# A change to a kernel

A Trainium2 kernel in raw Bass. Each change is traced through the code before it is run; then its result is given, and at the end why.

## The inputs

From the reference program:

~~~python
D_MODEL = 1024
BATCH = 1
SEQ = 256
DEPTH = 1
CHUNK = 64
Q_BLOCK = 128
DA_HEADS = 8
DA_HEAD_DIM = 64
SB_HEADS = 16
SB_HEAD_DIM = 64
DA_QK = DA_HEADS * DA_HEAD_DIM
DA_V = DA_HEADS * 2 * DA_HEAD_DIM
SB_W = SB_HEADS * SB_HEAD_DIM
IN_SIZES = (DA_QK, DA_QK, DA_QK, DA_QK, DA_V, SB_W, SB_W, SB_W, D_MODEL, D_MODEL)
IN_COLS = sum(IN_SIZES)
N_EXPERTS = 32
TOP_K = 4
D_EXPERT = D_MODEL
SWIGLU_LIMIT = 7.0
SWIGLU_ALPHA = 1.702
EXPERT_BLOCK = 256
EPS = 1e-6
kernel_name = "hybrid_diffattn_stickbreak_moe_adaln"
_drawn_inputs = setup_inputs
def setup_inputs(seed: int = 0) -> dict:
    key = jax.random.key(seed)
    ks = jax.random.split(key, 24)
    f32 = jnp.float32
    D, E, F = D_MODEL, N_EXPERTS, D_EXPERT
    nrm = lambda k, shape, s: jax.random.normal(k, shape, f32) * s
    return {
        "x": nrm(ks[0], (BATCH, SEQ, D), 1.0),
        "c": nrm(ks[1], (BATCH, D), 1.0),
        "w_ada": nrm(ks[2], (DEPTH, D, 6 * D), 0.5 * D ** -0.5),
        "b_ada": nrm(ks[3], (DEPTH, 6 * D), 0.02),
        "norm1_g": 1.0 + nrm(ks[4], (DEPTH, D), 0.02),
        "w_in": nrm(ks[5], (DEPTH, D, IN_COLS), D ** -0.5),
        "lam_q1": nrm(ks[6], (DEPTH, DA_HEAD_DIM), 0.1),
        "lam_k1": nrm(ks[7], (DEPTH, DA_HEAD_DIM), 0.1),
        "lam_q2": nrm(ks[8], (DEPTH, DA_HEAD_DIM), 0.1),
        "lam_k2": nrm(ks[9], (DEPTH, DA_HEAD_DIM), 0.1),
        "subln_g": 1.0 + nrm(ks[10], (DEPTH, 2 * DA_HEAD_DIM), 0.02),
        "w_pa": nrm(ks[11], (DEPTH, DA_V, D), DA_V ** -0.5),
        "w_pb": nrm(ks[12], (DEPTH, SB_W, D), SB_W ** -0.5),
        "w_o": nrm(ks[13], (DEPTH, D, D), D ** -0.5),
        "norm2_g": 1.0 + nrm(ks[14], (DEPTH, D), 0.02),
        "router_w": nrm(ks[15], (DEPTH, D, E), D ** -0.5),
        "router_b": nrm(ks[16], (DEPTH, E), 0.01),
        "w_gu": nrm(ks[17], (DEPTH, E, D, 2 * F), D ** -0.5),
        "b_gu": nrm(ks[18], (DEPTH, E, 2 * F), 0.02),
        "w_down": nrm(ks[19], (DEPTH, E, F, D), F ** -0.5),
        "b_down": nrm(ks[20], (DEPTH, E, D), 0.02),
        "final_g": 1.0 + nrm(ks[21], (D,), 0.02),
    }
def setup_inputs(seed=0):
    import zlib
    import numpy as np
    out = dict(_drawn_inputs(seed))
    spreads = {}
    factors = {'norm1_g': 3.512,
     'lam_q1': 4.032,
     'lam_k2': 8.0,
     'subln_g': 10.862,
     'b_gu': 8.0,
     'b_down': 34.804,
     'final_g': 20.578,
     'norm2_g': 3.26,
     'router_b': 4.493}
    for name, (base, spread) in spreads.items():
        noise = np.random.default_rng([zlib.crc32(name.encode()), seed]).standard_normal(out[name].shape)
        drawn = base * np.exp(spread * noise) if base else spread * noise
        out[name] = __import__('jax').numpy.asarray(drawn.astype(out[name].dtype))
    for name, factor in factors.items():
        out[name] = (out[name] * factor).astype(out[name].dtype)
    return out
~~~

## The kernel

This version passes the check below. Parts that the changes do not touch are left out, as marked.

~~~python
import math
from contextlib import ExitStack
import concourse.bass as bass
import numpy as np
from concourse import mybir
F32 = mybir.dt.float32
I32 = mybir.dt.int32
ALU = mybir.AluOpType
ACT = mybir.ActivationFunctionType
AX = mybir.AxisListType
P = 128
D = 1024
T = 256
KT = D // P
TT = T // P
DH = 64
DAH, SBH = 8, 16
CHUNKMASK = 64
NE, TOPK = 32, 4
# ... lines 20 to 25 left out
ADA_COLS = 2048
# ... lines 27 to 33 left out
CAP = 64
FCAP = 32
FURTHER_BLOCKS = (T - CAP) // FCAP
# ... lines 37 to 40 left out
class Order:
    def __init__(self, engine, sem):
        self.engine, self.sem, self.base, self.steps = engine, sem, 0, 0
    def then(self, instruction):
        instruction.then_inc(self.sem, 1)
        self.steps += 1
        self.engine.wait_ge(self.sem, self.base + self.steps)
    def start_at(self, base):
        self.base, self.steps = base, 0
def build(nc, x, c, w_ada, b_ada, norm1_g, w_in, lam_q1, lam_k1, lam_q2, lam_k2, subln_g, w_pa, w_pb, w_o,
          norm2_g, router_w, router_b, w_gu, b_gu, w_down, b_down, final_g, out):
    ctx = ExitStack()
    with ctx:
        def sb(name, shape, dt=F32):
            return ctx.enter_context(nc.sbuf_tensor(name, shape, dt))
        def sem(name):
            return ctx.enter_context(nc.semaphore(name))
        gu_ring = sb("gu_ring", [P, 16, 2048])
        down_ring = sb("down_ring", [P, 4, 2048])
# ... lines 60 to 71 left out
        xres = sb("xres", [P, TT, D])
        xn = sb("xn", [P, TT, D])
        scratch = sb("scratch", [P, 5120])
        at = [0]
        def part(n):
# ... lines 77 to 79 left out
        da_s = part(4 * 384).rearrange("p (b m n) -> p b m n", b=2, m=2)
        sb_t = part(2 * 384).rearrange("p (b n) -> p b n", b=2)
# ... lines 82 to 84 left out
        sb_l = part(3 * 384).rearrange("p (b n) -> p b n", b=3)
        sb_a = part(3 * 384).rearrange("p (b n) -> p b n", b=3)
        dist = part(384)
# ... lines 88 to 92 left out
        xT = part(512).rearrange("p (j a s) -> p j a s", j=4, a=2)
        g_sb = part(512).rearrange("p (j a s) -> p j a s", j=4, a=2)
        sig = part(512).rearrange("p (j a s) -> p j a s", j=4, a=2)
        u_sb = part(512).rearrange("p (j a s) -> p j a s", j=4, a=2)
        act_sb = part(512).rearrange("p (j a s) -> p j a s", j=4, a=2)
        x_raw, g_raw, u_raw, y_sb, g2b = part(512), part(512), part(512), part(512), part(512)
        lg, r_a, r_b = (scratch[:, 3072 + 64 * n:3136 + 64 * n].rearrange("p (t e) -> p t e", t=TT)
# ... lines 100 to 111 stand in the diff
        neg_ones, neg_tri = back[:, 0:P], back[:, P:2 * P]
        vec = sb("vec", [P, R_END])
        bgu = sb("bgu", [P, NE, 16])
        mod = sb("mod", [P, 48])
        a1 = sb("a1", [P, KT])
        a2 = sb("a2", [P, KT])
        lam = sb("lam", [P, 4])
        nsub = sb("nsub", [P, 1])
        stat = sb("stat", [P, 8])
        smax = sb("smax", [P, 2, 4])
        ssum = sb("ssum", [P, 2, 4])
        srec = sb("srec", [P, 2, 4])
        osq = sb("osq", [P, 16])
        rw_sb = sb("rw_sb", [P, KT, NE])
        rb_sb = sb("rb_sb", [1, NE])
        shift = sb("shift", [P, NE])
        top8 = sb("top8", [P, TT, 8])
        r1 = sb("r1", [P, TT, NE + 1])
        sel = sb("sel", [P, TT, NE])
# ... lines 131 to 137 stand in the diff
        vt_pairs = xn[0:12, 1, 0:2 * P]
        fgb = xn[:, 0, :]
        bgu_rows = gu_ring[:, 11, 0:512]
        bank = [ctx.enter_context(nc.psum_tensor(f"bank{n}", [P, 512], F32)) for n in range(8)]
        slot_in = [sem(f"slot_in{n}") for n in range(16)]
# ... lines 143 to 217 left out
        passes_ready = sem("passes_ready")
# ... lines 219 to 223 left out
        xraw_ready = sem("xraw_ready")
        takenT_done = sem("takenT_done")
        xTe_ready = sem("xTe_ready")
# ... lines 227 to 232 left out
        act_ready = sem("act_ready")
        back_done = sem("back_done")
        back_ready = sem("back_ready")
# ... lines 236 to 238 left out
        f_onehot = sem("f_onehot")
        f_gated = sem("f_gated")
        f_taken = sem("f_taken")
        f_xraw = sem("f_xraw")
        f_takenT = sem("f_takenT")
        f_xT_ready = sem("f_xT_ready")
        f_gu_done = sem("f_gu_done")
# ... lines 246 to 251 left out
        f_act = sem("f_act")
# ... lines 253 to 255 left out
        f_added = sem("f_added")
        f_own = sem("f_own")
        f_mark = sem("f_mark")
# ... lines 259 to 266 left out
        def wait_group(eng, group, h):
            chunk = 2 * group + h
            eng.wait_ge(slot_in[group_slots(group)[h]], (chunk // 8 + 1) * 16)
        USES = [7] * 4 + [8] * 4 + [0] * 8
# ... lines 271 to 283 stand in the diff
            return 28 + 2 * n
        def turn_pa(half):
            return 36 + half + (2 if half >= 2 else 0)
# ... lines 287 to 292 left out
        def _(sp):
            def load_gu(expert, half, j):
                first = 8 * half + 2 * j
                sp.dma_start(gu_ring[:, first:first + 2, :].rearrange("p r n -> p (r n)"),
                             w_gu[0, bass.ds(expert, 1), j * 2 * P:(j + 1) * 2 * P, :]
                             .rearrange("a (p r) n -> p (a r n)", r=2)).then_inc(slot_in[first], 16)
            def load_down(expert, a):
                sp.dma_start(down_ring[:, 2 * a:2 * a + 2, :].rearrange("p s n -> p (s n)"),
                             w_down[0, bass.ds(expert, 1), a * 4 * P:(a + 1) * 4 * P, :]
                             .rearrange("a (p r) n -> p (a r n)", r=4)).then_inc(down_in[a], 16)
            def load_group_chunk(n, h):
                w, g = GROUPS[n]
                slot = group_slots(n)[h]
                sp.dma_start(group_chunk(n, h), weights[w][0, h * 512:(h + 1) * 512, g * CW:(g + 1) * CW]
                             .rearrange("(k p) n -> p k n", p=P)).then_inc(slot_in[slot], 16)
            weights = {"in": w_in, "pa": w_pa, "pb": w_pb, "o": w_o}
            for a in range(2):
                for kt in range(KT):
                    if (a, kt) == (0, 2):
                        for rows_, src in ((slice(R_C, R_N1), c[0, :].rearrange("(r f) -> r f", f=P)),
# ... lines 313 to 316 left out
                            sp.dma_start(xn[rows_, 0, 0:P], src).then_inc(small_in, 16)
                    sp.dma_start(ada_chunk(kt, a), w_ada[0, kt * P:(kt + 1) * P, 0:ADA_COLS]
# ... lines 319 to 321 left out
            for n, (w, g) in enumerate(GROUPS):
                if n < 2:
                    continue
                if n == len(GROUPS) - 1:
                    sp.wait_ge(sbpv_done, SBH)
                    for half in range(2):
                        sp.dma_start(y_sb[64 * half:64 * half + NE, :], b_down[0, :, half * 512:(half + 1) * 512]
# ... lines 329 to 332 left out
                if n >= 4:
                    former = GROUPS[n - 4]
                    if former[0] == "ada":
                        sp.wait_ge(ada_read, 2 * (former[1] - 4) + 2)
                    else:
                        sp.wait_ge(filled, 2 * FILL[former] + 2)
                if n == 4:
                    sp.dma_start(bgu_rows, b_gu[0, :, :].rearrange("e (x f) -> (e x) f", f=4 * P)).then_inc(bgu_in, 16)
                    sp.dma_start(rw_sb[:].rearrange("p (j r) e -> p j (r e)", r=2),
                                 router_w[0, :, :].rearrange("(j p r) e -> p j (r e)", p=P, r=2)).then_inc(router_in, 16)
                    sp.dma_start(rb_sb[:], router_b[0:1, :]).then_inc(router_in, 16)
                for h in range(2):
                    slot = group_slots(n)[h]
                    if w == "ada":
                        kt, cols = 2 * (g % 4) + h, slice(g // 4 * ADA_COLS, (g // 4 + 1) * ADA_COLS)
                        sp.dma_start(gu_ring[:, slot, :], w_ada[0, kt * P:(kt + 1) * P, cols]).then_inc(slot_in[slot], 16)
                    else:
                        load_group_chunk(n, h)
            for j in range(4):
                if j == 2:
                    sp.wait_ge(merged_ready, 4)
                    for pair in (2, 3):
                        load_gu(1, 1, pair)
                if j < 3:
                    sp.wait_ge(filled, 2 * (len(FILL) - 3 + j))
                else:
                    sp.wait_ge(mixed_done, 4)
                load_gu(0, 0, j)
            sp.wait_ge(x1_ready, 4)
# ... lines 362 to 374 stand in the diff
                load_item_gu(n * 2 + 1, 1)
                load_item_down(n * 2)
# ... lines 377 to 381 left out
            with sp.Fori(TOGETHER // 2 + 1, PAIRS) as n:
# ... lines 383 to 385 left out
            sp.wait_ge(taken_done, NE + 1)
            sp.dma_start(fgb, final_g.partition_broadcast(P)).then_inc(fg_in, 16)
            for tt in range(TT):
                sp.wait_ge(out_ready, tt + 1)
                sp.dma_start(out[0, tt * P:(tt + 1) * P, :], xres[:, tt, :]).then_inc(out_done, 16)
            sp.wait_ge(out_done, 16 * TT)
        @block.gpsimd
        def _(pool):
            own = Order(pool, pool_own)
            def tri(m, fill, keep_when, base, step, channel):
                return nc.gpsimd.affine_select(out=m, in_=m, compare_op=keep_when, fill=fill, base=base,
                                               pattern=[[step, P]], channel_multiplier=channel)
            nc.gpsimd.memset(ones[:], 1.0).then_inc(consts, 1)
            own.then(nc.gpsimd.memset(ident[:], 0.0))
            tri(ident[:], 1.0, ALU.not_equal, 0, -1, 1).then_inc(consts, 1)
            nc.gpsimd.iota(dist[:, 0:128], pattern=[[-1, 128]], base=0, channel_multiplier=1,
                           allow_small_or_imprecise_dtypes=True).then_inc(consts, 1)
            nc.gpsimd.iota(dist[:, 128:384], pattern=[[-1, 256]], base=P, channel_multiplier=1,
# ... lines 404 to 410 stand in the diff
            tri(neg_tri, 0.0, ALU.is_ge, 0, -1, 1).then_inc(consts, 1)
            own.then(nc.gpsimd.memset(before[:], 1.0))
            tri(before[:], 0.0, ALU.is_gt, 0, 1, -1).then_inc(consts, 1)
            def causal(m):
                v = m.rearrange("p (a n) -> p a n", a=3)[:, 0:3:2, :]
                return nc.gpsimd.affine_select(out=v, in_=v, compare_op=ALU.is_gt, fill=0.0, base=0,
                                               pattern=[[0, 2], [1, P]], channel_multiplier=-1)
# ... lines 418 to 425 left out
        def _(act):
            own = Order(act, act_own)
            A = nc.scalar.activation
            for row, a, b in ((R_LQ, lam_q1, lam_q2), (R_LK, lam_k1, lam_k2)):
                act.dma_start(xn[row:row + 1, 0, 0:DH], a[0:1, :]).then_inc(small_in, 16)
                act.dma_start(xn[row:row + 1, 0, DH:P], b[0:1, :]).then_inc(small_in, 16)
# ... lines 432 to 434 left out
            act.dma_start(xres[:, :, :], x[0, :, :].rearrange("(t p) n -> p t n", p=P)).then_inc(x_in, 16)
            nc.scalar.preload_act_table(ACT.Sqrt)
            act.wait_ge(x_in, 16)
            for tt in range(TT):
                A(hT[:, 4 * tt:4 * tt + 4, :], xres[:, tt, :].rearrange("p (k t) -> p k t", k=4), ACT.Square,
                  accum_out=stat[:, tt:tt + 1]).then_inc(sq_done, 1)
            act.wait_ge(ms_ready, 1)
            A(stat[:, 4:6], stat[:, 2:4], ACT.Sqrt).then_inc(root_ready, 1)
            act.wait_ge(lam_done, 1)
            for n in range(2):
                A(lam[:, n:n + 1], bank[(7, 4)[n]][:, 256:257], ACT.Exp).then_inc(lam_exp, 1)
            def copy_rows(part_):
                act.wait_ge(ada_summed, part_)
                A(rows[part_], bank[5][:, :], ACT.Copy).then_inc(rows_ready, 1)
            act.wait_ge(ada_first, 1)
            A(rows[0][:, 0:T], bank[5][:, 0:T], ACT.Copy).then_inc(rows_ready, 1)
# ... lines 451 to 456 left out
            def empty(g, h, turn):
# ... lines 458 to 468 left out
                A(dst, src, ACT.Copy, scale=scale).then_inc(emptied, 1)
            def differential(s):
# ... lines 471 to 479 left out
                if s >= 3:
# ... lines 481 to 484 left out
                    A(da_wT[:, h % 2, :], bank[6][:, 0:384], ACT.Copy).then_inc(wT_ready, 1)
# ... lines 486 to 495 left out
            A(osq[:], osq[:], ACT.Sqrt).then_inc(root_ready, 1)
            nc.scalar.preload_act_table_set("natural_log_exp_and_others")
            def weigh(h):
# ... lines 499 to 501 left out
                A(sb_a[:, h % 3, :], bank[2 + h % 4][:, 0:384], ACT.Exp).then_inc(sbw_ready, 1)
            def log_part(h):
                act.wait_ge(absz_ready, h + 1)
                own.then(A(sb_t[:, h % 2, :], sb_t[:, h % 2, :], ACT.Exp))
                A(sb_t[:, h % 2, :], sb_t[:, h % 2, :], ACT.Ln, bias=1.0).then_inc(ln_ready, 1)
            for s in range(24):
# ... lines 508 to 515 left out
                if s in (7, 9, 11, 13):
                    n = (s - 7) // 2
                    act.wait_ge(oaT_done, n + 1)
                    A(oaT[:, 2 * n:2 * n + 2, :].rearrange("p k t -> p (k t)"), bank[turn_oaT(n) % 2][:, :], ACT.Copy,
                      scale=nsub[:, 0:1]).then_inc(emptied, 1)
                if s == 19:
                    for n in range(2):
                        act.wait_ge(g1b_done, n + 1)
                        A(g1b[:, n * 512:(n + 1) * 512], bank[turn_g1b(n) % 2][:, :], ACT.Copy).then_inc(emptied, 1)
# ... lines 525 to 530 left out
                if s == SBH + 2:
                    act.wait_ge(emptied, EMPTIED_HT + turn_gate(7) + 1)
                    for i in range(2):
                        A(gateT[:, i, :, :], gateT[:, i, :, :], ACT.Sigmoid).then_inc(sigmoid_ready, 1)
            act.wait_ge(g2b_done, 1)
            A(g2b, bank[TURN_G2B % 2][:, :], ACT.Copy).then_inc(emptied, 1)
            for tt in range(TT):
                act.wait_ge(xT_done, 5 + 2 * tt)
                A(x1T[:, 0:4, tt * P:(tt + 1) * P], bank[(2, 0)[tt]][:, :].rearrange("p (k t) -> p k t", k=4), ACT.Copy
                  ).then_inc(x1T_low, 1)
                act.wait_ge(x1_ready, 2 * tt + 2)
                A(xn[:, tt, :], xres[:, tt, :], ACT.Square, accum_out=stat[:, tt:tt + 1]).then_inc(sq_done, 1)
                act.wait_ge(ms_ready, 3 + tt)
                A(stat[:, 4 + tt:5 + tt], stat[:, 2 + tt:3 + tt], ACT.Sqrt).then_inc(root_ready, 1)
            for tt in range(TT):
                act.wait_ge(top_ready, tt + 1)
                A(r_b[:, tt, :], lg[:, tt, :], ACT.Exp, bias=small[:, tt:tt + 1]).then_inc(gexp_ready, 1)
            def copy_back(item):
                act.wait_ge(back_done, item + 2)
                A(back[:], bank[5][:, 0:T], ACT.Copy).then_inc(back_ready, 1)
# ... lines 551 to 554 left out
            def in_blocks(columns):
                return columns.rearrange("s (j p) -> s j p", p=P)
            def copy_taken(item):
# ... lines 558 to 563 stand in the diff
                A(sig, g_sb, ACT.Sigmoid, scale=ALPHA).then_inc(sig_ready, 1)
                act.wait_ge(gu_used, item * 8 + 8)
# ... lines 566 to 577 stand in the diff
            copy_taken(0)
            copy_back(-1)
# ... lines 580 to 586 stand in the diff
                act.wait_ge(given_added, NE * 4 + 2 * tt + 2)
                A(xn[:, 1, :] if tt else scratch[:, 0:D], xres[:, tt, :], ACT.Square, accum_out=stat[:, tt:tt + 1]
                  ).then_inc(sq_done, 1)
                act.wait_ge(ms_ready, 5 + tt)
                A(stat[:, 4 + tt:5 + tt], stat[:, 2 + tt:3 + tt], ACT.Sqrt).then_inc(root_ready, 1)
        @block.vector
        def _(dve):
            own = Order(dve, dve_own)
            V = nc.vector
            def root_mean(n, tiles_done):
                dve.wait_ge(sq_done, 2 * tiles_done)
                V.tensor_scalar(stat[:, 2:4], stat[:, 0:2], 1.0 / D, EPS, ALU.mult, ALU.add).then_inc(ms_ready, 1)
# ... lines 599 to 610 left out
            V.tensor_copy(c_cols, vec[:, R_C:R_C + KT].unsqueeze(2).to_broadcast([P, KT, 32])).then_inc(vec_ready, 1)
# ... lines 612 to 614 left out
            for tt in range(TT):
                V.tensor_scalar(xn[:, tt, :], xres[:, tt, :], stat[:, 6 + tt:7 + tt], None, ALU.mult
# ... lines 617 to 619 left out
            own.then(V.tensor_scalar(lam[:, 2:3], lam[:, 2:3], -LAM_INIT, None, ALU.add))
# ... lines 621 to 624 left out
            def first_norm(a):
# ... lines 626 to 628 left out
                own.then(V.tensor_tensor(of(mod[:, 0:16]), of(bank[7][:, 0:16]), of(vec[:, R_ADA:R_ADA + 16]), ALU.add))
                V.scalar_tensor_tensor(a1[:, 4 * a:4 * a + 4], mod[:, M_SC1 + 4 * a:M_SC1 + 4 * a + 4], 1.0,
                                       vec[:, R_N1 + 4 * a:R_N1 + 4 * a + 4], op0=ALU.add, op1=ALU.mult).then_inc(mod_ready, 1)
# ... lines 632 to 662 left out
            def combine(h):
# ... lines 664 to 670 left out
                dve.wait_ge(dve_own, own.base + own.steps)
# ... lines 672 to 712 left out
            V.tensor_scalar(osq[:], osq[:], 1.0 / (2 * DH), EPS, ALU.mult, ALU.add).then_inc(ms_ready, 1)
# ... lines 714 to 728 left out
            V.tensor_tensor(oav, oav, osq[:].unsqueeze(2).to_broadcast([P, 16, P]), ALU.mult).then_inc(oa_ready, 1)
            for pair in range(SBH // 2 + 2):
# ... lines 731 to 737 left out
                if pair == 0:
                    dve.wait_ge(cols_done, ADA_PARTS + 1)
                    own.then(V.tensor_tensor(mod[:, 16:48], bank[7][:, 16:48], vec[:, R_ADA + 16:R_ADA + 48], ALU.add))
                    V.scalar_tensor_tensor(a2[:], mod[:, M_SC2:M_SC2 + 8], 1.0, vec[:, R_N2:R_N2 + 8],
                                           op0=ALU.add, op1=ALU.mult).then_inc(mod_ready, 1)
# ... lines 743 to 747 left out
                if pair >= 2:
                    dve.wait_ge(sbpv_done, 2 * pair - 2)
                    V.tensor_copy(obT[:, pair - 2, :], bank[6 + pair % 2][:, 0:T]).then_inc(obT_ready, 1)
# ... lines 751 to 766 left out
            for n in range(4):
# ... lines 768 to 772 left out
                V.tensor_tensor(dst, dst, tmp[:, n % 2, :], ALU.add).then_inc(merged_ready, 1)
# ... lines 774 to 776 left out
            V.tensor_tensor(shift[:], shift[:], bank[1][:, KT * NE:(KT + 1) * NE], ALU.add).then_inc(shift_ready, 1)
            dve.wait_ge(shift_ready, 1)
            def route(tt):
# ... lines 780 to 783 left out
                V.tensor_scalar(small[:, tt:tt + 1], top8[:, tt, 0:1], -1.0, None, ALU.mult).then_inc(top_ready, 1)
                fourth = top8[:, tt, TOPK - 1:TOPK]
                own.then(V.tensor_scalar(sel[:, tt, :], lg[:, tt, :], fourth, None, ALU.is_gt))
                own.then(V.tensor_reduce(small[:, 2 + tt:3 + tt], sel[:, tt, :], AX.X, ALU.add))
                own.then(V.tensor_scalar(r_a[:, tt, :], lg[:, tt, :], fourth, None, ALU.is_equal))
                own.then(V.tensor_tensor_scan(r1[:, tt, 0:NE], r_a[:, tt, :], ones[:, 0:NE],
                                              small[:, 2 + tt:3 + tt], op0=ALU.add, op1=ALU.mult))
                own.then(V.scalar_tensor_tensor(r_a[:, tt, :], r1[:, tt, 0:NE], TOPK + 0.5, r_a[:, tt, :],
                                                op0=ALU.is_lt, op1=ALU.mult))
                V.tensor_tensor(sel[:, tt, :], sel[:, tt, :], r_a[:, tt, :], ALU.add).then_inc(sel_ready, 1)
                dve.wait_ge(sel_ready, tt + 1)
            def add_mixed(n):
                tt, cols = n // 2, slice((n % 2) * 512, (n % 2 + 1) * 512)
# ... lines 797 to 799 left out
                own.then(V.tensor_tensor(tmp[:, n % 2, :], bank[(0, 1, 6, 7)[n]][:, :], g1b[:, cols], ALU.mult))
                V.tensor_tensor(xres[:, tt, cols], xres[:, tt, cols], tmp[:, n % 2, :], ALU.add).then_inc(x1_ready, 1)
            def rank(tt):
                dve.wait_ge(rank_done, tt + 1)
                own.then(V.scalar_tensor_tensor(r1[:, tt, 0:NE], bank[2 + tt][:, 0:NE], 1.0, sel[:, tt, :],
                                                op0=ALU.add, op1=ALU.mult))
            def pick_first(tt):
                return V.tensor_scalar(onehot[:, tt, :], iota[:], r1[:, tt, 0:1], None, ALU.is_equal)
            add_mixed(0)
            add_mixed(1)
            for tt in range(TT):
# ... lines 811 to 814 left out
                V.tensor_scalar(stat[:, 2 + tt:3 + tt], stat[:, tt:tt + 1], 1.0 / D, EPS, ALU.mult, ALU.add
# ... lines 816 to 818 left out
                V.tensor_scalar(xn[:, tt, :], xres[:, tt, :], stat[:, 6 + tt:7 + tt], None, ALU.mult
# ... lines 820 to 823 left out
                if tt == 0:
                    add_mixed(3)
                    V.memset(r1[:, :, NE:NE + 1], 0.0)
                    rank(0)
                    pick_first(0).then_inc(first_picked, 1)
# ... lines 829 to 835 stand in the diff
            own.then(V.tensor_tensor(r_b[:], r_b[:], sel[:], ALU.mult))
            own.then(V.tensor_reduce(small[:, 4:6], r_b[:], AX.X, ALU.add))
            own.then(V.reciprocal(small[:, 6:8], small[:, 4:6]))
            V.memset(gated[:], 0.0)
            own.then(V.tensor_tensor(gates[:, :, 0:NE], r_b[:], small[:, 6:8].unsqueeze(2).to_broadcast([P, TT, NE]), ALU.mult))
            own.then(V.tensor_copy(gated[:, :, 0, 0:NE], gates[:, :, 0:NE]))
            V.tensor_copy(gated[:, :, 1, 0:NE], gates[:, :, 0:NE]).then_inc(gated_ready, 1)
            def pick(item):
                for tt in range(TT):
                    last = V.tensor_scalar(onehot[:, tt, :], iota[:], r1[:, tt, bass.ds(item, 1)], None, ALU.is_equal)
# ... lines 846 to 848 left out
            def take(item):
                dve.wait_ge(takenT_done, item + 1)
                own.then(V.tensor_tensor(xT, blocks(6), wide(a2[:, :]), ALU.mult))
                V.tensor_tensor(xT, xT, wide(mod[:, M_SH2:M_SH2 + 8]), ALU.add).then_inc(xTe_ready, 1)
            def blocks(b):
                return bank[b][:, :].rearrange("p (j a s) -> p j a s", j=4, a=2)
            def wide(t):
# ... lines 856 to 862 stand in the diff
            V.tensor_tensor(y_sb, y_sb, g2b, ALU.mult).then_inc(y_ready, 1)
            def add_given(item):
                for n in range(4):
                    tt, half = n // 2, n % 2
                    cols = slice(half * 512, (half + 1) * 512)
# ... lines 868 to 873 stand in the diff
                for tt in range(TT):
                    for a in range(2):
                        last = V.tensor_scalar(gated[:, tt, a, :], iota[:], r1[:, tt, bass.ds(item, 1)],
                                               gates[:, tt, bass.ds(item, 1)], ALU.is_equal, ALU.mult)
                        if 2 * tt + a < 3:
                            own.then(last)
# ... lines 880 to 885 stand in the diff
                dve.wait_ge(gmin_ready, item + 1)
                dve.wait_ge(sig_ready, item + 1)
                own.then(V.tensor_tensor(sig, sig, g_sb, ALU.mult))
                dve.wait_ge(uT_done, item + 1)
                for a in range(2):
                    u, u_bias = u_sb[:, :, a, :], bias[:, 8 + 4 * a:12 + 4 * a].unsqueeze(2).to_broadcast([P, 4, CAP])
                    own.then(V.tensor_tensor(u, blocks(3)[:, :, a, :], u_bias, ALU.add))
# ... lines 893 to 898 stand in the diff
            further_own = Order(dve, f_own)
            FURTHER = 1 + 1 + 1 + 1 + 1
            def further(expert, b, k):
                f = further_own
                dve.wait_ge(f_mark, k + 1)
                f.start_at(k * FURTHER)
                bias = bgu[:, bass.ds(expert, 1), :].rearrange("p e r -> p (e r)")
                def by_rows(t):
                    return t.rearrange("p (a j) -> p j a", a=2).unsqueeze(3).to_broadcast([P, 4, 2, FCAP])
                def by_quarters(t):
                    return t.rearrange("p (q c) -> p c q", c=2).unsqueeze(3).to_broadcast([P, 2, 4, FCAP])
# ... lines 910 to 927 stand in the diff
                f.then(V.tensor_tensor(u, raw[:, :, 2:4, :], by_rows(bias[:, 8:16]), ALU.add))
                f.then(V.tensor_scalar(u, u, LIMIT, -LIMIT, ALU.min, ALU.max))
# ... lines 930 to 936 stand in the diff
                for n in range(4):
# ... lines 938 to 953 stand in the diff
            dve.wait_ge(fg_in, 16)
            for tt in range(TT):
                dve.wait_ge(sq_done, 5 + tt)
                V.tensor_scalar(stat[:, 2 + tt:3 + tt], stat[:, tt:tt + 1], 1.0 / D, EPS, ALU.mult, ALU.add
# ... lines 958 to 961 left out
                V.scalar_tensor_tensor(xres[:, tt, :], xres[:, tt, :], stat[:, 6 + tt:7 + tt], fgb,
                                       op0=ALU.mult, op1=ALU.mult).then_inc(out_ready, 1)
        @block.tensor
        def _(pe):
# ... lines 966 to 968 left out
            nc.tensor.transpose(bank[7][:, 0:R_END], vt, ident[0:R_END, 0:R_END]).then_inc(vecT_done, 1)
            pe.wait_ge(pairs_in, 32)
            for r in range(2):
                last = nc.tensor.transpose(bank[5][:, 12 * r:12 * r + 12], vt_pairs[:, r:2 * P:2], ident[0:12, 0:12])
# ... lines 973 to 978 left out
            def ada_products(kt, chunk):
                for q in range(4):
                    last = M(bank[5][32 * q:32 * q + 32, 0:T], c_cols[:, kt, :], chunk[:, q // 2, q % 2 * T:(q % 2 + 1) * T],
# ... lines 982 to 990 left out
            def ada_columns(part_):
                pe.wait_ge(rows_ready, part_ + 1)
                for q in (0, 2):
                    in_pairs = 4 * part_ + q in (M_SH2 // 4, M_SC2 // 4)
                    for blk in range(4):
                        cols = slice(16 * part_ + 4 * q + blk, 16 * part_ + 4 * q + blk + 5, 4)
                        first = 2 * P * (blk // 2) + blk % 2
# ... lines 998 to 1025 left out
            def project(g, h, b, turn):
# ... lines 1027 to 1039 left out
                cols = slice((2 * h + b) * P, (2 * h + b + 1) * P)
# ... lines 1041 to 1045 left out
            def differential(s):
                if s < DAH:
# ... lines 1048 to 1050 left out
                    for n in range(2):
                        for i in range(2):
                            part = slice(64 * i, 64 * i + 64)
# ... lines 1054 to 1056 left out
                            else:
                                M(bank[2 + i][:, 128:384], q[:, P:T], k, start=True, stop=True).then_inc(scores_done, 1)
# ... lines 1059 to 1066 left out
                if s >= 4:
# ... lines 1068 to 1072 left out
                    cols = slice(h * P, (h + 1) * P)
                    M(dst[:, 0:128], wt[:, 0:P], v_sb[:, 0, 0, cols], start=True, stop=True)
                    M(dst[:, 128:256], wt[:, P:2 * P], v_sb[:, 0, 0, cols], start=True, stop=False)
                    M(dst[:, 128:256], wt[:, 2 * P:3 * P], v_sb[:, 0, 1, cols], start=False, stop=True).then_inc(pv_done, 1)
# ... lines 1077 to 1115 left out
            def heads_z(pair):
# ... lines 1117 to 1123 left out
                for n in range(2):
                    for i in range(2):
                        h, part = 2 * pair + i, slice(64 * i, 64 * i + 64)
# ... lines 1127 to 1140 left out
            def heads_values(pair):
# ... lines 1142 to 1148 left out
                for n in range(2):
                    for i in range(2):
                        h = 2 * pair + i
                        dst = bank[6 + pair % 2][64 * i:64 * i + 64, :]
                        a, cols = sb_a[:, h % 3, :], slice(h * DH, (h + 1) * DH)
# ... lines 1154 to 1229 left out
            def transpose_x1(tt, half, b):
                pe.wait_ge(x1_ready, 2 * tt + half + 1)
                for n in range(4):
                    first = half * 512 + (n // 2) * 2 * P + n % 2
# ... lines 1234 to 1274 left out
            def take(item, tiles=range(TT), early=False):
# ... lines 1276 to 1279 left out
                for tt in tiles:
                    for a in range(2):
                        last = M(bank[4][64 * a:64 * a + 64, :], onehot[:, tt, :], xn[:, tt, a * 512:(a + 1) * 512],
# ... lines 1283 to 1285 left out
            def transposes(b, src):
                for j in range(4):
                    last = nc.tensor.transpose(bank[b][:, j * P:(j + 1) * P], src[:, j * P:(j + 1) * P], ident[:])
                return last
            def take_transposed(item):
                pe.wait_ge(xraw_ready, item + 1)
                transposes(6, x_raw).then_inc(takenT_done, 1)
            def way_back(item):
                pe.wait_ge(gated_ready, item + 2)
                for tt in range(TT):
                    last = nc.tensor.transpose(bank[5][:, tt * P:(tt + 1) * P],
                                               gated[:, tt, :, :].rearrange("p a s -> p (a s)"), ident[:])
                last.then_inc(back_done, 1)
            def give(item):
                pe.wait_ge(y_ready, item + 2)
                pe.wait_ge(back_ready, item + 2)
                for n in range(4):
                    tt, a = n // 2, n % 2
                    rows_ = slice(64 * a, 64 * a + 64)
# ... lines 1305 to 1310 stand in the diff
                        a = f % 2
                        last = M(bank[f // 2][64 * a:64 * a + 64, :], xT[:, kt % 4, kt // 4, :],
                                 gu_ring[:, 8 * half + kt, f * 512:(f + 1) * 512],
# ... lines 1314 to 1318 left out
                for kt in range(KT):
                    if kt % 2 == 0:
                        pe.wait_ge(slot_in[8 * half + kt], fills * 16 + 16 * USES[8 * half + kt])
# ... lines 1322 to 1333 left out
                take(item + 1, (0,))
                pe.wait_ge(raw_ready, item * 2 + 2)
# ... lines 1336 to 1341 stand in the diff
                    if kt % (KT // 2) == 0:
                        pe.wait_ge(act_ready, item * 2 + (1 + 2 * kt // KT))
                    if kt % 4 == 0:
                        pe.wait_ge(down_in[kt // 4], item * 16 + 16)
                    for a in range(2):
                        last = M(bank[7][64 * a:64 * a + 64, :], act_sb[:, kt % 4, kt // 4, :],
                                 down_ring[:, kt // 2, (kt % 2) * D + a * 512:(kt % 2) * D + (a + 1) * 512],
                                 start=kt == 0, stop=kt == KT - 1, skip_group_check=True)
# ... lines 1350 to 1377 stand in the diff
                                 start=kt == 0, stop=kt == KT - 1, skip_group_check=True)
                last.then_inc(f_gu_done, 1)
                pe.wait_ge(f_raw, k + 1)
                transposes(2, g_raw).then_inc(f_guT_done, 1)
                pe.wait_ge(y_ready, expert + 1)
                pe.wait_ge(f_act, k + 1)
                for kt in range(KT):
                    if kt % 4 == 0:
# ... lines 1386 to 1392 stand in the diff
                pe.wait_ge(f_back_ready, k + 1)
                pe.wait_ge(f_y_ready, k + 1)
# ... lines 1395 to 1404 stand in the diff
            for tt in range(TT):
                last = M(bank[0][0:NE, 0:1], sel[:, tt, :], ones[:, 0:1], start=tt == 0, stop=tt == TT - 1)
# ... lines 1407 to 1410 left out
            M(bank[3][0:1, 0:NE], over[:, FURTHER_BLOCKS:FURTHER_BLOCKS + 1], ident[0:NE, 0:NE], start=True, stop=True)
            M(bank[3][0:1, NE:2 * NE], over[:, FURTHER_BLOCKS:FURTHER_BLOCKS + 1], before[0:NE, 0:NE], start=True, stop=True).then_inc(passes_done, 1)
            way_back(-1)
            take_transposed(0)
# ... lines 1415 to 1421 stand in the diff
        "w_o", "norm2_g", "router_w", "router_b", "w_gu", "b_gu", "w_down", "b_down", "final_g"]
def kernel(**inputs):
# ... lines 1424 to 1431 left out
    args.append(nc.dram_tensor("out", (1, T, D), F32, kind="ExternalOutput").ap())
    build(nc, *args)
    return run_bass_kernel_spmd(nc, [arrays], core_ids=[0]).results[0]["out"]
~~~

## The check

Each version is built for the chip and then run in the instruction-level simulator with its race detector on. The run must end, and the outputs must be finite and agree with the reference within bounds. A version can fail by a data race, a semaphore race, a deadlock, NaN or inf, wrong values, a read of memory that it has not written, or a refusal by the build. The simulator fills memory that was never written with NaN and refuses most reads of bytes that still belong to an earlier tile.

## Change 1, to the kernel above

~~~diff
--- before.py
+++ after.py
@@ -100,12 +100,15 @@
                         for n in range(3))
         f_xT = u_sb.rearrange("p j a s -> p (j a s)")[:, 0:KT * FCAP].rearrange("p (c q s) -> p c q s", c=2, q=4)
         f_y = g_raw
-        f_back = u_raw[:, 0:T]
+        f_back, f_x = u_raw[:, 0:T], u_raw[:, T:T + 2 * P]
+        f_act_sb = g_sb[:, :, :, FCAP:2 * FCAP]
         ident = sb("ident", [P, P])
         ones = sb("ones", [P, P])
         before = sb("before", [P, P])
         iota = sb("iota", [P, CAP])
-        pass_start = sb("pass_start", [P, FURTHER_BLOCKS])
+        pass_start = sb("pass_start", [P, FURTHER_BLOCKS + 1])
+        f_pick = sb("f_pick", [P, TT, FCAP])
+        f_gates = sb("f_gates", [P, TT, 2, 2 * FCAP])
         onehot = sb("onehot", [P, TT, CAP])
         gated = sb("gated", [P, TT, 2, CAP])
         back = sb("back", [P, T])
@@ -131,7 +134,7 @@
         gates = sb("gates", [P, TT, NE])
         over = sb("over", [NE, FURTHER_BLOCKS + 1])
         passes_f = sb("passes_f", [1, 2, NE])
-        passes = sb("passes", [1, 2, NE], I32)
+        passes = sb("passes", [1, 3, NE], I32)
         small = sb("small", [P, 8])
         first_of = ident[:, 0:P:32]
         vt = xn[0:R_END, 0, 0:P]
@@ -271,13 +274,17 @@
         def ada_chunk(kt, a):
             chunk = down_ring[:, kt, :] if kt < 4 else gu_ring[:, 7 + kt, :]
             return chunk.rearrange("p (q n) -> p q n", q=2)[:, :, a * CW:(a + 1) * CW]
-        def further_passes(eng, expert, one_pass):
-            count = eng.value_load(passes[0:1, 0, bass.ds(expert, 1)], min_val=0, max_val=FURTHER_BLOCKS)
+        def further_count(eng, expert):
+            return eng.value_load(passes[0:1, 0, bass.ds(expert, 1)], min_val=0, max_val=FURTHER_BLOCKS)
+        def further_passes(eng, expert, count, one_pass):
             with eng.If(count > 0):
                 before_it = eng.value_load(passes[0:1, 1, bass.ds(expert, 1)], min_val=0, max_val=T * TOPK // FCAP)
-                with eng.Fori(0, FURTHER_BLOCKS) as b:
-                    with eng.If(count > b):
-                        one_pass(b, before_it + b)
+                with eng.Fori(0, 2) as part:
+                    with eng.If(count > part * (FURTHER_BLOCKS // 2)):
+                        with eng.Fori(0, FURTHER_BLOCKS // 2) as n:
+                            b = part * (FURTHER_BLOCKS // 2) + n
+                            with eng.If(count > b):
+                                one_pass(b, before_it + b)
         def turn_gate(half):
             return 24 + half + max(0, half - 3)
         def turn_oaT(n):
@@ -362,13 +369,17 @@
             sp.wait_ge(g2b_done, 1)
             load_gu(1, 1, 1)
             def load_item_gu(item, half):
+                passes_made = sp.value_load(passes[0:1, 2, bass.ds(item - 1, 1)], min_val=1, max_val=T * TOPK // FCAP + 1)
                 for j in range(4):
                     sp.wait_ge(gu_used, item * 8 + (2 * j - 14))
+                    if j == 0:
+                        sp.wait_ge(f_gu_done, passes_made)
                     load_gu(item, half, j)
             def load_item_down(item):
                 for a in range(2):
                     sp.wait_ge(down_used, item * 2 + (a - 1))
                     load_down(item, a)
+            sp.wait_ge(passes_ready, 1)
             load_item_gu(2, 0)
             load_item_down(1)
             with sp.Fori(1, TOGETHER // 2) as n:
@@ -404,7 +415,7 @@
                            allow_small_or_imprecise_dtypes=True).then_inc(consts, 1)
             nc.gpsimd.iota(iota[:], pattern=[[1, CAP]], base=1, channel_multiplier=0,
                            allow_small_or_imprecise_dtypes=True).then_inc(consts, 1)
-            nc.gpsimd.iota(pass_start[:], pattern=[[FCAP, FURTHER_BLOCKS]], base=CAP, channel_multiplier=0,
+            nc.gpsimd.iota(pass_start[:], pattern=[[FCAP, FURTHER_BLOCKS + 1]], base=CAP, channel_multiplier=0,
                            allow_small_or_imprecise_dtypes=True).then_inc(consts, 1)
             nc.gpsimd.memset(neg_ones, -1.0).then_inc(consts, 1)
             own.then(nc.gpsimd.memset(neg_tri, -1.0))
@@ -558,6 +569,7 @@
                 act.wait_ge(taken_done, item + 1)
                 A(x_raw.rearrange("s (b r p) -> s b r p", b=2, r=2), by_pairs(bank[4][:, :]), ACT.Copy).then_inc(xraw_ready, 1)
             def expert(item):
+                count = further_count(act, item)
                 act.wait_ge(g_done, item + 1)
                 A(in_blocks(g_raw), by_fours(bank[0][:, :]), ACT.Copy).then_inc(raw_ready, 1)
                 act.wait_ge(gmin_ready, item + 1)
@@ -566,12 +578,13 @@
                 A(in_blocks(u_raw), by_fours(bank[1][:, :]), ACT.Copy).then_inc(raw_ready, 1)
                 copy_taken(item + 1)
                 copy_back(item)
+                further_passes(act, item, count, further)
             def further(b, k):
                 act.wait_ge(f_taken, k + 1)
-                A(in_blocks(x_raw[:, 0:2 * P]), bank[4][:, 0:2 * P].rearrange("s (p r) -> s r p", r=2), ACT.Copy).then_inc(f_xraw, 1)
+                A(in_blocks(f_x), bank[4][:, 0:2 * P].rearrange("s (p r) -> s r p", r=2), ACT.Copy).then_inc(f_xraw, 1)
                 act.wait_ge(f_back_done, k + 1)
                 A(f_back, bank[5][:, 0:T], ACT.Copy).then_inc(f_back_ready, 1)
-                act.wait_ge(f_gu_done, k + 1)
+                act.wait_ge(f_gu_done, k + 2)
                 A(in_blocks(g_raw), by_fours(bank[0][:, :]), ACT.Copy).then_inc(f_raw, 1)
                 act.wait_ge(f_gmin, k + 1)
                 A(sig[:, :, :, 0:FCAP], g_sb[:, :, :, 0:FCAP], ACT.Sigmoid, scale=ALPHA).then_inc(f_sig, 1)
@@ -580,7 +593,6 @@
             act.wait_ge(passes_ready, 1)
             nc.scalar.preload_act_table(ACT.Sigmoid)
             with act.Fori(0, NE) as n:
-                further_passes(act, n, further)
                 expert(n)
             A(small[:, 0:1], stat[:, 4:5], ACT.Sqrt)
             for tt in range(TT):
@@ -829,7 +841,7 @@
             rank(1)
             pick_first(1).then_inc(onehot_ready, 1)
             dve.wait_ge(counts_done, 1)
-            own.then(V.tensor_scalar(over[:, 0:FURTHER_BLOCKS], pass_start[0:NE, :], bank[0][0:NE, 0:1], None, ALU.is_lt))
+            own.then(V.tensor_scalar(over[:, 0:FURTHER_BLOCKS], pass_start[0:NE, 0:FURTHER_BLOCKS], bank[0][0:NE, 0:1], None, ALU.is_lt))
             V.tensor_reduce(over[:, FURTHER_BLOCKS:FURTHER_BLOCKS + 1], over[:, 0:FURTHER_BLOCKS], AX.X, ALU.add
                             ).then_inc(over_ready, 1)
             dve.wait_ge(gexp_ready, 2)
@@ -856,7 +868,8 @@
                 return t.rearrange("p (a j) -> p j a", a=2).unsqueeze(3).to_broadcast([P, 4, 2, CAP])
             dve.wait_ge(passes_done, 1)
             own.then(V.tensor_copy(passes_f[:].rearrange("p a e -> p (a e)"), bank[3][0:1, 0:2 * NE]))
-            V.tensor_copy(passes[:], passes_f[:]).then_inc(passes_ready, 1)
+            V.tensor_scalar(passes[:, 2, :], passes_f[:, 1, :], 1.0, None, ALU.add)
+            V.tensor_copy(passes[:, 0:2, :], passes_f[:]).then_inc(passes_ready, 1)
             take(0)
             dve.wait_ge(bdown_in, 32)
             dve.wait_ge(emptied, EMPTIED_HT + TURN_G2B + 1)
@@ -868,6 +881,15 @@
                     dve.wait_ge(given_done, item * 4 + (n + 5))
                     V.tensor_tensor(xres[:, tt, cols], xres[:, tt, cols], bank[4 + n][:, :], ALU.add
                                     ).then_inc(given_added, 1)
+            def further_pick(expert, first, made):
+                for tt in range(TT):
+                    V.tensor_scalar(f_pick[:, tt, :], iota[:, 0:FCAP], first,
+                                    r1[:, tt, bass.ds(expert, 1)], ALU.add, ALU.is_equal).then_inc(f_onehot, 1)
+                dve.wait_ge(f_onehot, made * 2 + 2)
+                for tt in range(TT):
+                    V.tensor_scalar(f_gates[:, tt, :, :].rearrange("p a (k s) -> p (a k) s", k=2),
+                                    f_pick[:, tt, :].unsqueeze(1).to_broadcast([P, 4, FCAP]),
+                                    gates[:, tt, bass.ds(expert, 1)], None, ALU.mult).then_inc(f_gated, 1)
             def expert(item):
                 bias = bgu[:, bass.ds(item, 1), :].rearrange("p e r -> p (e r)")
                 dve.wait_ge(back_ready, item + 1)
@@ -880,6 +902,9 @@
                 last.then_inc(gated_ready, 1)
                 pick(item + 1)
                 add_given(item - 1)
+                count = further_count(dve, item)
+                before_it = dve.value_load(passes[0:1, 1, bass.ds(item, 1)], min_val=0, max_val=T * TOPK // FCAP)
+                further_pick(item, pass_start[:, 0:1], item + before_it)
                 dve.wait_ge(gT_done, item + 1)
                 own.then(V.tensor_tensor(g_sb, blocks(2), wide(bias[:, 0:8]), ALU.add))
                 V.tensor_scalar(g_sb, g_sb, LIMIT, None, ALU.min).then_inc(gmin_ready, 1)
@@ -893,6 +918,7 @@
                     own.then(V.tensor_scalar(u, u, LIMIT, -LIMIT, ALU.min, ALU.max))
                     V.scalar_tensor_tensor(act_sb[:, :, a, :], u, 1.0, sig[:, :, a, :], op0=ALU.add, op1=ALU.mult
                                            ).then_inc(act_ready, 1)
+                further_passes(dve, item, count, lambda b, k: further(item, b, k))
                 take(item + 1)
                 dve.wait_ge(down_used, item * 2 + 2)
                 V.tensor_tensor(y_sb, bank[7][:, :], g2b, ALU.mult).then_inc(y_ready, 1)
@@ -910,18 +936,11 @@
                 taken = bank[6][:, 0:KT * FCAP].rearrange("p (c q s) -> p c q s", c=2, q=4)
                 raw = bank[2][:, :].rearrange("p (j f s) -> p j f s", j=4, f=4)
                 g, u, sg = g_sb[:, :, :, 0:FCAP], u_sb[:, :, :, 0:FCAP], sig[:, :, :, 0:FCAP]
-                for tt in range(TT):
-                    V.tensor_scalar(onehot[:, tt, 0:FCAP], iota[:, 0:FCAP], pass_start[:, bass.ds(b, 1)],
-                                    r1[:, tt, bass.ds(expert, 1)], ALU.add, ALU.is_equal).then_inc(f_onehot, 1)
-                dve.wait_ge(f_onehot, k * 2 + 2)
-                dve.wait_ge(back_ready, expert + 1)
-                for tt in range(TT):
-                    V.tensor_scalar(gated[:, tt, :, :].rearrange("p a (k s) -> p (a k) s", k=2),
-                                    onehot[:, tt, 0:FCAP].unsqueeze(1).to_broadcast([P, 4, FCAP]),
-                                    gates[:, tt, bass.ds(expert, 1)], None, ALU.mult).then_inc(f_gated, 1)
+                dve.wait_ge(act_ready, expert * 2 + 2)
                 dve.wait_ge(f_takenT, k + 1)
                 f.then(V.tensor_tensor(f_xT, taken, by_quarters(a2[:, :]), ALU.mult))
                 V.tensor_tensor(f_xT, f_xT, by_quarters(mod[:, M_SH2:M_SH2 + 8]), ALU.add).then_inc(f_xT_ready, 1)
+                further_pick(expert, pass_start[:, bass.ds(b + 1, 1)], expert + k + 1)
                 dve.wait_ge(f_guT_done, k + 1)
                 f.then(V.tensor_tensor(g, raw[:, :, 0:2, :], by_rows(bias[:, 0:8]), ALU.add))
                 V.tensor_scalar(g, g, LIMIT, None, ALU.min).then_inc(f_gmin, 1)
@@ -930,7 +949,7 @@
                 dve.wait_ge(f_gmin, k + 1)
                 dve.wait_ge(f_sig, k + 1)
                 f.then(V.tensor_tensor(sg, sg, g, ALU.mult))
-                V.scalar_tensor_tensor(act_sb[:, :, :, 0:FCAP], u, 1.0, sg, op0=ALU.add, op1=ALU.mult).then_inc(f_act, 1)
+                V.scalar_tensor_tensor(f_act_sb, u, 1.0, sg, op0=ALU.add, op1=ALU.mult).then_inc(f_act, 1)
                 assert f.steps == FURTHER
                 dve.wait_ge(f_down_done, k + 1)
                 V.tensor_tensor(f_y, bank[7][:, :], g2b, ALU.mult).then_inc(f_y_ready, 1)
@@ -938,16 +957,16 @@
                     tt, half = n // 2, n % 2
                     cols = slice(half * 512, (half + 1) * 512)
                     dve.wait_ge(f_given, k * 4 + (n + 1))
-                    V.tensor_tensor(xres[:, tt, cols], xres[:, tt, cols], bank[4 + n][:, :], ALU.add).then_inc(f_added, 1)
+                    V.tensor_tensor(xres[:, tt, cols], xres[:, tt, cols], bank[n][:, :], ALU.add).then_inc(f_added, 1)
                 dve.wait_ge(f_added, k * 4 + 4)
                 V.memset(small[:, 7:8], 0.0).then_inc(f_mark, 1)
             PER = 3 + 1 + 1 + 1 + 2 * 2 + 1
             start = own.steps
             dve.wait_ge(passes_ready, 1)
             V.memset(small[:, 7:8], 0.0).then_inc(f_mark, 1)
+            V.memset(small[:, 6:7], 0.0).then_inc(f_gu_done, 1)
             with dve.Fori(0, NE) as n:
                 own.start_at(n * PER + start)
-                further_passes(dve, n, lambda b, k: further(n, b, k))
                 expert(n)
                 assert own.steps == PER
             add_given(NE - 1)
@@ -1305,6 +1324,7 @@
                     M(bank[4 + n][:, :], back[rows_, tt * P:(tt + 1) * P], y_sb[rows_, :], start=True, stop=True
                       ).then_inc(given_done, 1)
             def expert(item, half, fills):
+                count = further_count(pe, item)
                 pe.wait_ge(xTe_ready, item + 1)
                 def gate_up(kt, parts):
                     for f in parts:
@@ -1336,6 +1356,7 @@
                 transposes(3, u_raw).then_inc(uT_done, 1)
                 take(item + 1, (1,))
                 way_back(item)
+                further_passes(pe, item, count, lambda b, k: further(item, half, fills, k))
                 for kt in range(KT):
                     if kt == KT // 2:
                         take_transposed(item + 1)
@@ -1350,28 +1371,27 @@
                     if kt % 4 == 3:
                         last.then_inc(down_used, 1)
             def further(expert, half, fills, k):
-                pe.wait_ge(xTe_ready, expert + 1)
-                pe.wait_ge(back_ready, expert + 1)
-                pe.wait_ge(f_onehot, k * 2 + 2)
+                pe.wait_ge(xraw_ready, expert + 2)
+                pe.wait_ge(f_onehot, (expert + k) * 2 + 2)
                 for tt in range(TT):
                     for q in range(4):
-                        last = M(bank[4][FCAP * q:FCAP * (q + 1), 0:2 * P], onehot[:, tt, 0:FCAP],
+                        last = M(bank[4][FCAP * q:FCAP * (q + 1), 0:2 * P], f_pick[:, tt, :],
                                  xn[:, tt, q * 2 * P:(q + 1) * 2 * P], start=tt == 0, stop=tt == TT - 1,
                                  skip_group_check=True)
                 last.then_inc(f_taken, 1)
-                pe.wait_ge(f_gated, k * 2 + 2)
+                pe.wait_ge(f_gated, (expert + k) * 2 + 2)
+                pe.wait_ge(back_ready, expert + 2)
                 for tt in range(TT):
                     last = nc.tensor.transpose(bank[5][:, tt * P:(tt + 1) * P],
-                                               gated[:, tt, :, :].rearrange("p a s -> p (a s)"), ident[:])
+                                               f_gates[:, tt, :, :].rearrange("p a s -> p (a s)"), ident[:])
                 last.then_inc(f_back_done, 1)
                 pe.wait_ge(f_xraw, k + 1)
                 for c in range(2):
-                    last = nc.tensor.transpose(bank[6][:, c * P:(c + 1) * P], x_raw[:, c * P:(c + 1) * P], ident[:])
+                    last = nc.tensor.transpose(bank[6][:, c * P:(c + 1) * P], f_x[:, c * P:(c + 1) * P], ident[:])
                 last.then_inc(f_takenT, 1)
+                pe.wait_ge(f_mark, k + 1)
                 pe.wait_ge(f_xT_ready, k + 1)
                 for kt in range(KT):
-                    if kt % 2 == 0:
-                        pe.wait_ge(slot_in[8 * half + kt], fills * 16 + 16 * USES[8 * half + kt])
                     for f in range(4):
                         last = M(bank[0][FCAP * f:FCAP * (f + 1), :], f_xT[:, kt % 2, kt // 2, :],
                                  gu_ring[:, 8 * half + kt, f * 512:(f + 1) * 512],
@@ -1386,7 +1406,7 @@
                         pe.wait_ge(down_in[kt // 4], expert * 16 + 16)
                     for a in range(2):
                         row = 64 * a + FCAP * (kt % 2)
-                        last = M(bank[7][row:row + FCAP, :], act_sb[:, kt % 4, kt // 4, 0:FCAP],
+                        last = M(bank[7][row:row + FCAP, :], f_act_sb[:, kt % 4, kt // 4, :],
                                  down_ring[:, kt // 2, (kt % 2) * D + a * 512:(kt % 2) * D + (a + 1) * 512],
                                  start=kt < 2, stop=kt >= KT - 2, skip_group_check=True)
                 last.then_inc(f_down_done, 1)
@@ -1395,10 +1415,8 @@
                 for n in range(4):
                     tt, a = n // 2, n % 2
                     rows_ = slice(64 * a, 64 * a + 64)
-                    M(bank[4 + n][:, :], f_back[rows_, tt * P:(tt + 1) * P], f_y[rows_, :], start=True, stop=True
+                    M(bank[n][:, :], f_back[rows_, tt * P:(tt + 1) * P], f_y[rows_, :], start=True, stop=True
                       ).then_inc(f_given, 1)
-                pe.wait_ge(f_added, k * 4 + 4)
-                nc.tensor.transpose(bank[2][:, 0:P], ident[:], ident[:])
             take(0, (0,), early=True)
             keep_busy(3, 6)
             rank(1)
@@ -1415,7 +1433,6 @@
             pe.wait_ge(passes_ready, 1)
             with pe.Fori(0, PAIRS) as n:
                 for half in range(2):
-                    further_passes(pe, n * 2 + half, lambda b, k: further(n * 2 + half, half, n + 1, k))
                     expert(n * 2 + half, half, n + 1)
             give(NE - 1)
 _INS = ["x", "c", "w_ada", "b_ada", "norm1_g", "w_in", "lam_q1", "lam_k1", "lam_q2", "lam_k2", "subln_g", "w_pa", "w_pb",
~~~

### Trace

1. The hunks in order.
- Buffers: `f_x` is `u_raw[:, 256:512]`; `f_act_sb` is columns 32..63 of `g_sb`; `pass_start` has 7 columns; `f_pick` and `f_gates` are new; `passes` gets a third row.
- `further_count` is split off; the pass loop becomes 2 parts of 3 blocks.
- SP: `load_item_gu` also waits on `f_gu_done`; `passes_ready` is awaited first.
- Pool: `pass_start` iota is 7 wide.
- ACT: passes run after `copy_back(item)`; `f_x` replaces `x_raw`; the `f_gu_done` wait is `k + 2`.
- DVE: `pass_start` is sliced to 6 for `over`; row 2 of `passes` is written; `further_pick` runs once per expert and once per pass; passes run before `take(item + 1)`; adds read banks 0..3; a memset increments `f_gu_done`.
- PE: passes run after `way_back(item)`; `slot_in` waits and the closing transpose go; `f_given` products go to banks 0..3.

2. Shapes. `FURTHER_BLOCKS` is (256-64)/32 = 6. Part 0 gives b = 0, 1, 2 and part 1 gives 3, 4, 5. `pass_start[:, bass.ds(b + 1, 1)]` reaches column 6, which exists and holds 256. `pass_start[0:NE, 0:FURTHER_BLOCKS]` matches `over[:, 0:6]`. `f_gates` viewed as `(a k) s` is [P, 4, 32], matching the broadcast. Both pointer scalars of the pick are fp32 in SBUF. New space is 256 B, 1024 B and under 400 B more; the total is not formed here.

3. Who writes row 2 of `passes`? `V.tensor_scalar(passes[:, 2, :], passes_f[:, 1, :], 1.0, None, ALU.add)` carries no increment; the following copy carries `passes_ready`. The Trainium skill's PSUM page states that the VectorE queue is strict FIFO and that engine-attached updates fire on completion, so the later increment stands behind the earlier write. `passes_f` is guarded by `own.then`. SP, ACT, PE and DVE all wait for `passes_ready` before loading.

4. Does SP overwrite gate/up weights that a pass still reads? Item i shares slots with i-2. SP loads `passes[0, 2, i-1]`, the passes before expert i-1, plus 1. That counts all passes through expert i-2, plus the DVE mark. For i = 2 with two passes at expert 0, the value is 3: mark plus two. For i = 31 the index is 30. The wait at j = 0 precedes all four loads on SP. Closed.

5. Can that wait deadlock? A later pass of expert i-2 needs that expert's down weights. The printed order is `load_item_gu(2, 0)`, `load_item_down(1)`, `load_item_gu(n * 2 + 1, 1)`, `load_item_down(n * 2)`, so down(i-2) is issued before gu(i). The down load of i-1 waits on main-product `down_used`, which now follows the passes on PE and therefore covers their `down_ring` reads. No cycle appears. The loads of the left-out loop lines are not printed.

6. Two engines now increment `f_gu_done`. Can PE's increment arrive first? PE reaches it only after `f_xT_ready` of k = 0, issued by DVE well after `V.memset(small[:, 6:7], 0.0).then_inc(f_gu_done, 1)`. DVE completes in order, so the mark is always first. ACT at k = 0 waits for 2, at k = 3 for 5; each needs that pass's increment.
`small[:, 6:7]` was last read for `gates`, behind `own.then`.

7. Pick numbering. The initial pick of expert e has `made` = e + before(e). Pass k uses pick number e + k and makes e + k + 1. With expert 0 having two passes, the picks are 0, 1, 2; expert 1 starts with number 1 + 2 = 3. PE for expert 1, k = 2 waits for (1+2)*2+2 = 8, the end of pick 3. The unused last pick is counted for both sides. With no passes, the count advances by 2 per expert, also matched.

8. Are `f_pick` and `f_gates` overwritten while PE reads them? DVE makes the next pick after `dve.wait_ge(f_takenT, k + 1)`, and PE's take products and gate transposes precede that increment. PE matmuls complete in program order. On DVE itself `f_onehot` is awaited before `f_gates` reads `f_pick`, and later `then` waits separate successive picks.

9. Banks 4, 5, 6. PE waits `xraw_ready >= expert + 2`, so ACT has copied the next expert's rows from bank 4, and `back_ready >= expert + 2` before bank 5. For bank 6, `add_given(item - 1)` precedes `further_pick` on DVE, so the `f_onehot` wait covers its reads; main `blocks(6)` was read before `xTe_ready`. Between passes, `f_xraw`, `f_back_ready` and `f_xT_ready` close each reuse.

10. Banks 0..3 and 7. Main bank 0 and 1 are copied before `raw_ready` `item * 2 + 2`; banks 2 and 3 are consumed before `act_ready`, which DVE awaits ahead of `f_xT_ready`. Pass products into banks 0..3 follow `f_act` and `f_y_ready`. The removed `f_added` wait is replaced between passes by `f_mark >= k + 1`, which for k = 1 needs the first pass's mark after its four adds. After the last pass, the next expert's gate product waits `xTe_ready`, from a `take` behind those adds. Main down reuses bank 7 only after `f_y_ready`, after DVE's read.

11. SBUF reuse. Main `act_sb` must survive the passes: nothing in them writes it now. `f_act_sb` is read by PE until `f_down_done`, and DVE waits for that before any later `g_sb` write. `f_xT` lies in `u_sb` and `u` overwrites it after `f_guT_done`, when gate products are complete. `u_raw` is rewritten by ACT only after `f_taken`, which follows PE's `transposes(3, u_raw)`. `f_y` in `g_raw` follows the down product; ACT's next write waits for a later PE gate product, after the give products. `x_raw` keeps the next expert's rows.

12. Removed `slot_in` waits: the same expert's main gate/up product waited for every used slot earlier on PE, and step 4 prevents refilling. A cross-engine cycle is also tested: ACT's `copy_taken` and `copy_back` need PE's take and `way_back`, both before the passes; DVE's `take(item + 1)` needs `takenT_done` from main down, after passes on both engines. For item 31, column NE of `r1` is zeroed. All waits advance.

13. `f.steps` stays xT, g, u, u, sg = 5, and `own` gains no step in an expert, so both asserts hold. Forecast: no fault is found. The riskiest access is SP's refill of `gu_ring` against the postponed passes, closed by `sp.wait_ge(f_gu_done, passes_made)`. Residual doubt is space and the left-out SP and PE lines.

Verdict before the run: it passes the check (chance of passing: 84 in 100).

### Result

The version passed the check. It also gave the right result on a Trainium2 chip.

## Why change 1 passed

A near version failed with a data race:

~~~text
RaceCondition: Single-core race (core 0)
READ(f_pick) without proper synchronization with prior op WRITE(f_pick) which is DVE instruction #1004, but this READ is only synchronized with DVE instructions through #998.
Prior Instruction I-1747 : DVE TensorScalarPtr out=[dt.float32@f_pick_set:[[64, 128], [1, 32]]] in=[dt.float32@iota_set:[[64, 128], [1, 32]], dt.float32@pass_start_set:[[7, 128], [1, 1]], dt.float32@r1_set:R[DVE_tmp_1682][[66, 128], [1, 1]]] op0=AluOpType.add reverse0=False op1=AluOpType.is_equal reverse1=False apply_transpose=False is_tensor_scalar_addr=False is_scalar_tensor_tensor=False is_tensor_tensor_scan=False negate_second_output=False  update:S[f_onehot]++1
[cut]
~~~

From that version to this one:

~~~diff
--- before.py
+++ after.py
@@ -903,6 +903,7 @@
                 pick(item + 1)
                 add_given(item - 1)
-                further_pick(item, pass_start[:, 0:1], item)
                 count = further_count(dve, item)
+                before_it = dve.value_load(passes[0:1, 1, bass.ds(item, 1)], min_val=0, max_val=T * TOPK // FCAP)
+                further_pick(item, pass_start[:, 0:1], item + before_it)
                 dve.wait_ge(gT_done, item + 1)
                 own.then(V.tensor_tensor(g_sb, blocks(2), wide(bias[:, 0:8]), ALU.add))
~~~

The easiest break is the shared count in `further_pick`. Each expert makes one pick, and each pass makes another, so `f_onehot` rises by 2 for every expert and by 2 for every pass. The wait `dve.wait_ge(f_onehot, made * 2 + 2)` is met by the right increments only if `made` counts both. Here it is `item + before_it` for the first pick and `expert + k + 1` in a pass. PE waits for `(expert + k) * 2 + 2`, which matches.

The near version passed plain `item`. If expert 0 had two passes, three picks have raised `f_onehot` to 6 before expert 1 picks. The near wait asks for 4 and is already met; the right one asks for 8. `f_gates` then reads `f_pick` with nothing ordering it after the write.

The message fits. Its prior write adds `pass_start` at a fixed column and takes only `r1` through a register, which is the expert's own pick and not a pass's. The reader is not named; it is likely the DVE instruction that writes `f_gates`, since PE's count was already right.

If the reader is that DVE instruction, as inferred above, the message shows that the checker demands it too.

The trace in hindsight. Step 7 decided it: it counted picks 0, 1 and 2 for expert 0, number 3 for expert 1, and PE's wait of 8, all correct on recount. Step 8 named the DVE read of `f_pick` behind `f_onehot`, the very access the near version exposed. Steps 4, 6 and 13 also recount correctly: 3 for SP at item 2, 2 and 5 for ACT, and five `f.then` calls. The pass settles step 2's space total, and, for this run, the loads on left-out lines in step 5. Step 13's choice of the `gu_ring` refill as riskiest is a judgement; the near run shows the pick count was at least as delicate.

To carry over. When one semaphore counts events from an outer loop and from a data-dependent inner loop, recompute every wait after an outer trip that had inner trips. A same-engine VectorE read whose wait omits the inner count can be met by old increments.
